# A change to a kernel

A Trainium2 kernel in Tile for eight cores. Each change is traced through the code before it is run; then its result is given, and at the end why.

## The inputs

From the reference program:

~~~python
D_MODEL = 2048
BATCH = 1
SEQ = 256
DEPTH = 1
MIX_WIDTH = D_MODEL
DA_WIDTH = MIX_WIDTH // 2
RW_WIDTH = MIX_WIDTH - DA_WIDTH
DA_HEADS = 8
DA_V_DIM = DA_WIDTH // DA_HEADS
DA_QK_DIM = DA_V_DIM // 2
RW_HEAD_SIZE = 64
RW_HEADS = RW_WIDTH // RW_HEAD_SIZE
RW_DECAY_LORA = 64
RW_A_LORA = 64
RW_GATE_LORA = 160
IN_COLS = 3 * DA_WIDTH + 3 * RW_WIDTH
Q_BLOCK = 128
N_GROUPS = 4
EXPERTS_PER_GROUP = 8
N_EXPERTS = N_GROUPS * EXPERTS_PER_GROUP
TOP_K_IN_GROUP = 2
D_EXPERT = 512
MOE_BLOCK = 128
NORM_EPS = 1e-6
LN_X_EPS = 64e-5
kernel_name = 'hybrid_diffattn_rwkv7_hmoe'
~~~

The reference program's inputs, by name, type and shape, before any split over the cores:

~~~text
x: bfloat16 [1, 256, 2048]
g_mix: bfloat16 [1, 2048]
w_in: bfloat16 [1, 2048, 6144]
w_out: bfloat16 [1, 2048, 2048]
da_lambda_q1: bfloat16 [1, 64]
da_lambda_k1: bfloat16 [1, 64]
da_lambda_q2: bfloat16 [1, 64]
da_lambda_k2: bfloat16 [1, 64]
da_subln_g: bfloat16 [1, 128]
rw_mu_x: bfloat16 [1, 3, 2048]
rw_mu_rkv: bfloat16 [1, 3, 1024]
rw_w0: bfloat16 [1, 1024]
rw_w1: bfloat16 [1, 2048, 64]
rw_w2: bfloat16 [1, 64, 1024]
rw_a0: bfloat16 [1, 1024]
rw_a1: bfloat16 [1, 2048, 64]
rw_a2: bfloat16 [1, 64, 1024]
rw_g1: bfloat16 [1, 2048, 160]
rw_g2: bfloat16 [1, 160, 1024]
rw_k_k: bfloat16 [1, 1024]
rw_k_a: bfloat16 [1, 1024]
rw_r_k: bfloat16 [1, 16, 64]
rw_ln_w: bfloat16 [1, 1024]
rw_ln_b: bfloat16 [1, 1024]
g_ffn: bfloat16 [1, 2048]
moe_w_group: bfloat16 [1, 2048, 4]
moe_b_group: bfloat16 [1, 4]
moe_w_expert: bfloat16 [1, 2048, 32]
moe_b_expert: bfloat16 [1, 4, 8]
moe_w_gate: bfloat16 [1, 32, 2048, 512]
moe_w_up: bfloat16 [1, 32, 2048, 512]
moe_w_down: bfloat16 [1, 32, 512, 2048]
g_final: bfloat16 [2048]
~~~

## The kernel

This version passes the check below. Parts that the changes do not touch are left out, as marked.

~~~python
import math
import numpy as np
import ml_dtypes
from concourse import mybir
import concourse.bass as bass
from concourse.masks import make_identity
BF = mybir.dt.bfloat16
F32 = mybir.dt.float32
F32R = mybir.dt.float32r
ALU = mybir.AluOpType
ACT = mybir.ActivationFunctionType
AX = mybir.AxisListType
GROUP = [list(range(8))]
DEPSYNC = mybir.DependencyInfo(mybir.DependencyClass.Sync, mybir.DependencyReason.DATA)
LAM_INIT = 0.8 - 0.6 * math.exp(0.0)
CH = 64
def input_shard_spec():
    E = ("core_a", "core_b", "hbm")
    return {
        "w_out": (None, None, E),
        "rw_w1": (None, None, E), "rw_a1": (None, None, E), "rw_g1": (None, None, E),
        "rw_w2": (None, None, E), "rw_a2": (None, None, E), "rw_g2": (None, None, E),
# ... lines 23 to 29 left out
    }
def _consts():
    p = np.arange(128)[:, None]
    f = np.arange(128)[None, :]
    same = (p // 64) == (f // 64)
# ... lines 35 to 53 left out
def kernel(tc, ins, outs):
    nc = tc.nc
    V, S, P, T, D = nc.vector, nc.scalar, nc.gpsimd, nc.tensor, nc.sync
# ... lines 57 to 60 left out
    with tc.sbuf_pool(name="keep", bufs=1) as kp, tc.sbuf_pool(name="ring", bufs=4) as ring:
# ... lines 62 to 65 left out
        def ps(shape=(128, 512), dt=F32, w="A"):
            n = int(np.prod(shape[1:]))
            full = pools[w].tile([128, 512 if dt == F32 else 1024], dt, tag="bank", name="bank")
            ap = full[0:shape[0], 0:n]
            if len(shape) == 3:
                ap = ap.rearrange("p (a b) -> p a b", a=shape[1])
            elif len(shape) == 4:
                ap = ap.rearrange("p (a b c) -> p a b c", a=shape[1], b=shape[2])
            return ap
        idb_t = kp.tile([128, 128], BF, name="idb_t")
        idf_t = kp.tile([128, 128], F32, name="idf_t")
# ... lines 77 to 82 left out
        K = 1024
        R2, R1 = 0, 28 * K
        xt = ep.tile([128, 2, 2048], BF, name="xt", offset=R1)
        for b in range(2):
            D.dma_start(out=xt[:, b], in_=ins["x"][0, b * 128:(b + 1) * 128, :])
        gm = wk.tile([128, 16], BF, name="gm")
        S.dma_start(out=gm[:], in_=ins["g_mix"][0].rearrange("(p k) -> p k", p=128))
        mux = wk.tile([128, 3, 16], BF, name="mux")
        S.dma_start(out=mux[:], in_=ins["rw_mu_x"][0].rearrange("m (p k) -> p m k", p=128))
        lr = ep.tile([128, 16 * 36], BF, name="lr", offset=R1 + 8 * K)
# ... lines 93 to 95 left out
        S.dma_start(out=l_w, in_=ins["rw_w1"][0].rearrange("(p k) c -> p k c", p=128))
        S.dma_start(out=l_a, in_=ins["rw_a1"][0].rearrange("(p k) c -> p k c", p=128))
        S.dma_start(out=l_g, in_=ins["rw_g1"][0].rearrange("(p k) c -> p k c", p=128))
        S.preload_act_table_set("natural_log_exp_and_others")
        win = {q: ep.tile([128, 16, 128], BF, name=f"win{q}", offset=(R1 + K * (22 + 4 * (q - 3)) if q > 2 else R2 + K * (16 + 4 * q))) for q in (3, 4, 5, 0, 1, 2)}
        def load_win(q):
            return D.dma_start(out=win[q][:], in_=ins["w_in"][0].rearrange("(p k) c -> p k c", p=128)[:, :, bass.ds(pid * 128 + 1024 * q, 128)])
        load_win(3)
        cb = kp.tile([128, cb_np.shape[1]], BF, name="cb")
        D.dma_start(out=cb[:], in_=cb_d[:, :])
        load_win(4)
        load_win(5)
        pr = wk.tile([16, 128], BF, name="pr")
        P.memset(pr[:], 0.0)
        def load_pr():
            P.dma_start(out=pr[0:3, :], in_=ins["rw_mu_rkv"][0])
            for i, n in enumerate(("rw_w0", "rw_a0", "rw_k_k", "rw_k_a", "rw_ln_w", "rw_ln_b")):
                P.dma_start(out=pr[3 + i:4 + i, :], in_=ins[n][0:1, :])
            P.dma_start(out=pr[9:10, :], in_=ins["rw_r_k"][0].rearrange("h n -> (h n)").rearrange("(o n) -> o n", o=1))
        w2w = kp.tile([128, 128], BF, name="w2w")
        w2a = kp.tile([128, 128], BF, name="w2a")
        g2 = kp.tile([128, 2, 128], BF, name="g2")
# ... lines 118 to 120 left out
        D.dma_start(out=w2w[0:64, :], in_=ins["rw_w2"][0])
        D.dma_start(out=w2a[64:128, :], in_=ins["rw_a2"][0])
        D.dma_start(out=g2[0:80], in_=ins["rw_g2"][0].rearrange("(p two) c -> p two c", two=2))
# ... lines 124 to 128 left out
        eps_t = kp.tile([128, 6], F32, name="eps_t")
# ... lines 130 to 132 left out
        ones_t = kp.tile([128, 128], F32, name="ones_t")
        V.memset(ones_t[:], 1.0)
        ones = ones_t[:]
        onesb_t = kp.tile([128, 128], BF, name="onesb_t")
        V.memset(onesb_t[:], 1.0)
        onesb = onesb_t[:]
        iot_t = kp.tile([128, 64], F32, name="iot_t")
        P.iota(iot_t[:], pattern=[[1, 64]], base=0, channel_multiplier=0, allow_small_or_imprecise_dtypes=True)
        iot = iot_t[:]
        rev_t = kp.tile([128, 8], F32, name="rev_t")
        V.tensor_scalar(rev_t[:], iot[:, 0:8], -1.0, 8.0, op0=ALU.mult, op1=ALU.add)
        rev8 = rev_t[:]
        estk_t = wk.tile([128, 64], F32, name="estk_t")
        rst_t = wk.tile([128, 4, 64], F32, name="rst_t")
# ... lines 147 to 149 left out
        sc = wk.tile([128, 257], F32, name="sc")
        V.memset(sc[:, 0:1], 0.0)
        raws = [wk.tile([128, 257], F32, name=f"raw{i}") for i in range(3)]
        for t_ in raws:
            V.memset(t_[:, 0:1], 0.0)
        zwa = wk.tile([128, 256], F32, name="zwa")
        zg = wk.tile([128, 2, 256], F32, name="zg")
        V.memset(zg[:], 0.0)
        LW = ep.tile([128, 16, 128], BF, name="LW", offset=R1 + 18 * K)
        P.memset(LW[:, :, 108:128], 0.0)
        ltmp = ep.tile([128, 16, 36], F32, name="ltmp", offset=R1 + 9728)
# ... lines 161 to 166 left out
        AZ, RZ, BZ, KZ, VZ, YZ = (wk.tile([128, 4, 2, CH], F32, name=n) for n in ("AZ", "RZ", "BZ", "KZ", "VZ", "YZ"))
        qz = wk.tile([128, 2, 256], F32, name="qz")
        kd = wk.tile([128, 256], F32, name="kd")
        vt = wk.tile([128, 2, 128], F32, name="vt")
        cfx = wk.tile([128, 3, 128], F32, name="cfx")
        P.tensor_copy(cfx[:, 1:3].rearrange("p a f -> p (a f)"), cb[:, 1280:1536])
        P.tensor_copy(cfx[:, 0], cb[:, 256:384])
        blk1, c1, c2 = cfx[:, 0], cfx[:, 1], cfx[:, 2]
        w2wf, w2af, g2f = (wk.tile(sh, F32, name=n) for n, sh in (("w2wf", [128, 128]), ("w2af", [128, 128]), ("g2f", [128, 2, 128])))
# ... lines 176 to 178 left out
        ENG = mybir.EngineType
        ms = tc.manual_schedule(engines={ENG.PE, ENG.Activation, ENG.DVE, ENG.Pool})
        ms.__enter__()
        gmf = wk.tile([128, 16], F32, name="gmf")
        V.tensor_copy(gmf[:], gm[:])
        XT = ep.tile([128, 16, 2, 256], BF, name="XT", offset=R2)
        ssx = wk.tile([128, 2], F32, name="ssx")
        junk = ep.tile([128, 2048], BF, name="junk", offset=R1 + 14 * K)
        def hilo(k, k4):
            kt = k4 * 4 + k
            S.activation(XT[:, kt, 0, :], pts[k4][:, k, :], ACT.Copy, scale=gmf[:, kt:kt + 1])
            V.scalar_tensor_tensor(XT[:, kt, 1, :], pts[k4][:, k, :], gmf[:, kt:kt + 1], XT[:, kt, 0, :], op0=ALU.mult, op1=ALU.subtract)
        def mm(pp, w, k0, k1):
            for kt in range(k0, k1):
                for hl in range(2):
                    T.matmul(pp, lhsT=w[:, kt, :], rhs=XT[:, kt, hl, :], start=(kt == 0 and hl == 0), stop=(kt == 15 and hl == 1))
# ... lines 195 to 206 left out
        pl = ps((128, 256))
        def mmo(pp, w, i0, i1):
            for i in range(i0, i1):
                kt = ko[i]
                for hl in range(2):
                    T.matmul(pp, lhsT=w[:, kt, :], rhs=XT[:, kt, hl, :], start=(i == 0 and hl == 0), stop=(i == 15 and hl == 1))
# ... lines 213 to 216 left out
        lnx = wk.tile([128, 2], F32, name="lnx")
        rsx = wk.tile([128, 2], F32, name="rsx")
        S.activation(lnx[:], ssx[:], ACT.Ln, bias=eps6, scale=1.0 / 2048)
        S.activation(rsx[:], lnx[:], ACT.Exp, scale=-0.5)
        dg = wk.tile([128, 2, 128], F32, name="dg")
        for b in range(2):
            V.tensor_scalar(dg[:, b, :], idf, rsx[:, b:b + 1], None, op0=ALU.mult)
        V.tensor_tensor(estk_t[:], idf[:, 0:64], idf[:, 64:128], op=ALU.add)
        estk = estk_t[:]
        prb = ps((128, 256))
        T.matmul(prb, lhsT=ones, rhs=dg[:].rearrange("p b c -> p (b c)"), start=True, stop=True)
        rbc = kp.tile([128, 256], F32, name="rbc")
        S.copy(rbc[:], prb)
        ppt = ps((128, 16), BF)
        T.transpose(ppt, pr[:], idb[0:16, 0:16])
        prm = kp.tile([128, 16], F32, name="prm")
        V.tensor_copy(prm[:], ppt)
        c_mu = [prm[:, i:i + 1] for i in range(3)]
        c_w0, c_a0 = prm[:, 3:4], prm[:, 4:5]
        c_kk, c_ka, c_lnw, c_lnb, c_rk = (prm[:, i:i + 1] for i in (5, 6, 7, 8, 9))
        omka = kp.tile([128, 1], F32, name="omka")
        V.tensor_scalar(omka[:], c_ka, -1.0, 1.0, op0=ALU.mult, op1=ALU.add)
        pp1 = ps((128, 256))
        V.tensor_tensor(sc[:, 1:257], pl, rbc[:], op=ALU.mult)
        pz = ps((128, 256))
        T.matmul(pz, lhsT=c1, rhs=sc[:, 1:257], start=True, stop=False)
        T.matmul(pz, lhsT=c2, rhs=sc[:, 0:256], start=False, stop=True)
        mm(pp1, win[4], 0, 16)
        zl = wk.tile([128, 256], F32, name="zl")
        ze = wk.tile([128, 256], F32, name="ze")
        V.tensor_scalar(ze[:], pz, -40.0, None, op0=ALU.max)
        V.tensor_scalar(ze[0:32, :], ze[0:32, :], 2.0, None, op0=ALU.mult)
        S.activation(ze[:], ze[:], ACT.Exp, scale=-1.0)
        S.copy(zl[32:64, :], pz[32:64, :])
        S.activation(ze[:], ze[:], ACT.Ln, bias=one_b)
        S.activation(zl[0:32, :], ze[0:32, :], ACT.Exp, scale=-1.0)
        S.activation(zl[64:96, :], ze[64:96, :], ACT.Exp, scale=-1.0)
        zl_done = V.tensor_scalar(zl[0:32, :], zl[0:32, :], 2.0, -1.0, op0=ALU.mult, op1=ALU.add)
        with tc.collective(replica_groups=GROUP, shared_outs=[zwa[:], zg[:]], sems=1) as cc:
            (recv,) = cc.sems
            inc = 0
            for dst, src in ((zwa[0:64, :], zl[0:8, :]), (zwa[64:128, :], zl[32:40, :]),
                             (zg[0:80, 0, :], zl[64:74, :]), (zg[0:80, 1, :], zl[74:84, :])):
                inc += cc.remote_dma_broadcast_einops(dst, src, remote_sem=recv, repeat="R p f -> S (R p) f")
            cc.wait_inc(recv, inc, acquire=[zwa[:], zg[:]])
        for t_ in (BZ, KZ, VZ, AZ, RZ):
            P.memset(t_[:], 0.0)
        P.memset(qz[:], 0.0)
        P.memset(YZ[:], 0.0)
        tc.add_manual_dep(load_win(1).ins, zl_done.ins.name, DEPSYNC, reason="the broadcast first")
        load_win(2)
        pr2 = wk.tile([4, 128], BF, name="pr2")
        V.memset(pr2[:], 0.0)
        D.dma_start(out=pr2[0:1, :], in_=ins["da_subln_g"][0:1, :])
        D.dma_start(out=pr2[1:3, :], in_=ins["g_ffn"][0].rearrange("(a n) -> a n", a=2))
        lamr = wk.tile([1, 4, 64], BF, name="lamr")
        for i, n in enumerate(("da_lambda_q1", "da_lambda_k1", "da_lambda_q2", "da_lambda_k2")):
            D.dma_start(out=lamr[:, i, :], in_=ins[n][0:1, :])
        alib = wk.tile([128, 256], F32, name="alib")
        D.dma_start(out=alib[:], in_=al_d[bass.ds(pid, 1)].rearrange("o p f -> (o p) f"))
        wo = kp.tile([128, 16, 256], BF, name="wo")
        D.dma_start(out=wo[:], in_=ins["w_out"][0].rearrange("(k p) c -> p k c", p=128))
        xs = kp.tile([128, 2, 256], BF, name="xs")
        D.dma_start(out=xs[:], in_=ins["x"][0].rearrange("(b p) c -> p b c", p=128)[:, :, bass.ds(pid * 256, 256)])
        wr = kp.tile([128, 2, 36], BF, name="wr")
        D.dma_start(out=wr[:, :, 0:4], in_=ins["moe_w_group"][0].rearrange("(a p) g -> p a g", p=128))
        D.dma_start(out=wr[:, :, 4:36], in_=ins["moe_w_expert"][0].rearrange("(a p) g -> p a g", p=128))
        grow = kp.tile([1, 512], BF, name="grow")
        D.dma_start(out=grow[:, 0:256], in_=ins["g_ffn"][0:1, :])
        D.dma_start(out=grow[:, 256:512], in_=ins["g_final"].rearrange("(o n) -> o n", o=1))
        brow = kp.tile([1, 36], BF, name="brow")
        D.dma_start(out=brow[:, 0:4], in_=ins["moe_b_group"][0:1, :])
        D.dma_start(out=brow[:, 4:36], in_=ins["moe_b_expert"][0].rearrange("g e -> (g e)").rearrange("(o n) -> o n", o=1))
        wdmas = []
        def load_piece(kind, e, pool):
            if kind == "d":
                w = pool.tile([128, 8192], BF, tag="w", name="w").rearrange("p (k c) -> p k c", k=4)
                src = ins["moe_w_down"][0, e].rearrange("(k p) c -> p k c", p=128)
                parts = [(w[:, q], src[:, q]) for q in range(4)]
            else:
                w = pool.tile([128, 8192], BF, tag="w", name="w").rearrange("p (k c) -> p k c", k=16)
                src = ins["moe_w_gate" if kind == "g" else "moe_w_up"][0, e].rearrange("(k p) c -> p k c", p=128)
                parts = [(w[:, 4 * q:4 * q + 4], src[:, 4 * q:4 * q + 4]) for q in range(4)]
            for o, i in parts:
                dm = D.dma_start(out=o, in_=i)
                if len(wdmas) >= 2:
                    tc.add_manual_dep(dm.ins, wdmas[-2].ins.name, DEPSYNC, reason="pace")
                wdmas.append(dm)
            return w
        wseq = {}
# ... lines 307 to 311 left out
        NRING = 4
        for o in order[:NRING]:
            wseq[o] = load_piece(*o, ring)
        def shifted(i, pp):
            raw = raws[i]
            V.tensor_tensor(raw[:, 1:257], pp, rbc[:], op=ALU.mult)
            df = wk.tile([128, 256], F32, name="df")
            V.tensor_tensor(df[:], raw[:, 0:256], raw[:, 1:257], op=ALU.subtract)
            o = wk.tile([128, 256], F32, name=f"rkv{i}")
            V.scalar_tensor_tensor(o[:], df[:], c_mu[i], raw[:, 1:257], op0=ALU.mult, op1=ALU.add)
            return o
        r_ = shifted(0, pr0)
        k_ = shifted(1, pp1)
        pp2 = ps((128, 256))
        mm(pp2, win[5], 0, 3)
        wk0 = wk
        wk = ep
        moff = [R1]
        m2off = [R2]
        def wt(name, shape=(128, 256), dt=F32, at=None):
            nb = int(np.prod(shape[1:])) * (2 if dt == BF else 4)
            nb = (nb + 31) // 32 * 32
            o = moff[0] if at is None else at
            if at is None:
                moff[0] += nb
            return wk.tile(list(shape), dt, name=name, offset=o)
        def wt2(name, shape=(128, 256), dt=F32):
            nb = (int(np.prod(shape[1:])) * (2 if dt == BF else 4) + 31) // 32 * 32
            m2off[0] += nb
            return wk.tile(list(shape), dt, name=name, offset=m2off[0] - nb)
        da = {}
        def da_steps():
            pq = ps((128, 256), w="D")
            for i in range(8):
                mm(pq, win[0], 2 * i, 2 * i + 2)
                yield
            for j in range(2):
                V.tensor_tensor(qz[64 * j:64 * j + 64, j, :], pq[64 * j:64 * j + 64, :], rbc[64 * j:64 * j + 64, :], op=ALU.mult)
            pk = ps((128, 256), w="D")
            for i in range(8):
                mm(pk, win[1], 2 * i, 2 * i + 2)
                yield
            V.tensor_tensor(kd[:], pk, rbc[:], op=ALU.mult)
            pv = ps((128, 2, 128), w="D")
            for b in range(2):
                for kt in range(16):
                    for hl in range(2):
                        T.matmul(pv[:, b], lhsT=XT[:, kt, hl, b * 128:(b + 1) * 128], rhs=win[2][:, kt, :], start=(kt == 0 and hl == 0), stop=(kt == 15 and hl == 1))
                    if kt % 4 == 3:
                        yield
            for b in range(2):
                V.tensor_scalar(vt[:, b], pv[:, b], rsx[:, b:b + 1], None, op0=ALU.mult)
            lam4 = wk0.tile([1, 2, 64], F32, name="lam4")
            V.tensor_tensor(lam4[:], lamr[:, 0::2, :], lamr[:, 1::2, :], op=ALU.mult)
            lams = wk0.tile([1, 2], F32, name="lams")
            V.tensor_reduce(lams[:], lam4[:], axis=AX.X, op=ALU.add)
            S.activation(lams[:], lams[:], ACT.Exp)
            lamn = wk0.tile([1, 1], F32, name="lamn")
            V.tensor_tensor(lamn[:], lams[:, 1:2], lams[:, 0:1], op=ALU.subtract)
            V.tensor_scalar(lamn[:], lamn[:], -LAM_INIT, None, op0=ALU.add)
            ppt2 = ps((128, 4), BF, w="D")
            T.transpose(ppt2, pr2[:], idb[0:4, 0:4])
            prm2 = kp.tile([128, 4], F32, name="prm2")
            V.tensor_copy(prm2[:], ppt2)
            da["prm2"] = prm2
            plm = ps((128, 1), w="D")
            T.matmul(plm, lhsT=ones[0:1, :], rhs=lamn[:], start=True, stop=True)
            nlam = wk0.tile([128, 1], F32, name="nlam")
            V.tensor_copy(nlam[:], plm)
            csub = wk0.tile([128, 1], F32, name="csub")
            V.tensor_scalar(csub[:], prm2[:, 0:1], 1.0 - LAM_INIT, None, op0=ALU.mult)
            yield
            aT = wt("aT", (128, 2, 256), at=da_off + 6144)
            smt = [wt(f"sm{qb}", (128, 2, 256), at=da_off + 2048 + 2048 * qb) for qb in range(2)]
            for qb in (1, 0):
                nk = 128 * (qb + 1)
                sm = smt[qb]
                mx = wk0.tile([128, 2], F32, name=f"mx{qb}")
                zz = wk0.tile([128, 2], F32, name=f"zz{qb}")
                for j in range(2):
                    psc = ps((128, 256), w="D")
                    T.matmul(psc[:, 0:nk], lhsT=qz[:, j, qb * 128:(qb + 1) * 128], rhs=kd[:, 0:nk], start=True, stop=True)
                    V.scalar_tensor_tensor(sm[:, j, 0:nk], psc[:, 0:nk], 0.125, alib[:, 256 - nk:256], op0=ALU.mult, op1=ALU.add)
                V.tensor_reduce(mx[:], sm[:, :, 0:nk], axis=AX.X, op=ALU.max, negate=True)
                for j in range(2):
                    S.activation(sm[:, j, 0:nk], sm[:, j, 0:nk], ACT.Exp, bias=mx[:, j:j + 1], accum_out=zz[:, j:j + 1])
                V.reciprocal(zz[:], zz[:])
                V.tensor_tensor(zz[:, 1:2], zz[:, 1:2], nlam[:], op=ALU.mult)
                V.tensor_scalar(sm[:, 0, 0:nk], sm[:, 0, 0:nk], zz[:, 0:1], None, op0=ALU.mult)
                V.scalar_tensor_tensor(sm[:, 0, 0:nk], sm[:, 1, 0:nk], zz[:, 1:2], sm[:, 0, 0:nk], op0=ALU.mult, op1=ALU.add)
                yield
            for qb in (1, 0):
                for kb in range(qb + 1):
                    pt = ps((128, 128), w="D")
                    T.transpose(pt, smt[qb][:, 0, kb * 128:(kb + 1) * 128], idf)
                    S.copy(aT[:, kb, qb * 128:(qb + 1) * 128], pt)
                yield
            po = ps((128, 256), w="D")
            T.matmul(po[:, 0:128], lhsT=vt[:, 0], rhs=aT[:, 0, 0:128], start=True, stop=True)
            T.matmul(po[:, 128:256], lhsT=vt[:, 0], rhs=aT[:, 0, 128:256], start=True, stop=False)
            T.matmul(po[:, 128:256], lhsT=vt[:, 1], rhs=aT[:, 1, 128:256], start=False, stop=True)
            oda, osq = wt("oda", at=da_off + 8192), wt("osq", at=da_off + 10240)
            S.copy(oda[:], po)
            V.tensor_tensor(osq[:], oda[:], oda[:], op=ALU.mult)
            yield
            pos = ps((128, 256), w="D")
            T.matmul(pos, lhsT=ones, rhs=osq[:], start=True, stop=True)
            S.activation(osq[:], pos, ACT.Ln, bias=eps6, scale=1.0 / 128)
            S.activation(osq[:], osq[:], ACT.Exp, scale=-0.5)
            V.scalar_tensor_tensor(oda[:], oda[:], csub[:], osq[:], op0=ALU.mult, op1=ALU.mult)
            odh = wk0.tile([128, 2, 256], BF, name="odh")
            S.copy(odh[:, 0], oda[:])
            V.tensor_tensor(odh[:, 1], oda[:], odh[:, 0], op=ALU.subtract)
            da["odh"] = odh
            OD = wt2("OD", (128, 8, 2, 256), BF)
            da["OD"] = OD
            with tc.collective(replica_groups=GROUP, shared_outs=[OD[:]], sems=1) as cc:
                (recv,) = cc.sems
                inc = cc.remote_dma_broadcast_einops(OD[:].rearrange("p r a f -> p r (a f)"), odh[:].rearrange("p a f -> p (a f)"),
                                                     remote_sem=recv, repeat="R p f -> S p R f")
                cc.wait_inc(recv, inc, acquire=[OD[:]])
            yield
        steps = da_steps()
        def fill(n):
            for _ in range(n):
                next(steps, None)
        kk, sq, rn = wt("kk"), wt("sq"), wt("rn")
        S.activation(sq[:], k_[:], ACT.Square, scale=c_kk)
        mm(pp2, win[5], 3, 7)
        pss = ps((128, 256))
        T.matmul(pss, lhsT=blk1, rhs=sq[:], start=True, stop=True)
        V.tensor_scalar(rn[:], pss, 1e-24, None, op0=ALU.max)
        S.activation(rn[:], rn[:], ACT.Ln)
        S.activation(rn[:], rn[:], ACT.Exp, scale=-0.5)
        V.scalar_tensor_tensor(kk[:], k_[:], c_kk, rn[:], op0=ALU.mult, op1=ALU.mult)
        mm(pp2, win[5], 7, 10)
        pwa = ps((128, 2, 256))
        T.matmul(pwa[:, 0], lhsT=w2wf[:], rhs=zwa[:], start=True, stop=True)
# ... lines 450 to 463 left out
        V.scalar_tensor_tensor(kke[:], kk[:], -1.0, e1[:], op0=ALU.mult, op1=ALU.mult)
        k2, bv = wt("k2"), wt("bv")
        P.tensor_tensor(bv[:], kk[:], av[:], op=ALU.mult)
        V.tensor_scalar(k2[:], av[:], c_ka, omka[:], op0=ALU.mult, op1=ALU.add)
        P.tensor_tensor(k2[:], k2[:], k_[:], op=ALU.mult)
        S.activation(ecl[:], cl[:], ACT.Exp)
        S.activation(encl[:], cl[:], ACT.Exp, scale=-1.0)
        def c4(ap):
            return ap.rearrange("p (c s) -> p c s", c=4)
        def f2(ap):
            return ap.rearrange("p h s -> p (h s)")
        hsl = [slice(0, 64), slice(64, 128)]
        AR = wt("AR", (128, 4, 2, CH))
        V.tensor_tensor(AR[:, :, 0], c4(kke[:]), c4(ecl[:]), op=ALU.mult)
        for h, sl in enumerate(hsl):
            V.tensor_tensor(BZ[sl, :, h, :], c4(bv[sl, :]), c4(encl[sl, :]), op=ALU.mult)
        V.tensor_tensor(AR[:, :, 1], c4(r_[:]), c4(ecl[:]), op=ALU.mult)
        for h, sl in enumerate(hsl):
            P.tensor_tensor(KZ[sl, :, h, :], c4(k2[sl, :]), c4(encl[sl, :]), op=ALU.mult)
        mm(pp2, win[5], 10, 16)
        v_ = shifted(2, pp2)
        fill(7)
        RBT, AKT, RKT = wt("RBT", (128, 4, 128)), wt("AKT", (128, 4, 128)), wt("RKT", (128, 4, 128))
        pB, pK = ps((128, 4, 2, 64)), ps((128, 4, 2, 64))
        def products(zt, pp):
            for c in range(4):
                T.matmul(pp[:, c].rearrange("p a t -> p (a t)"), lhsT=f2(zt[:, c]), rhs=AR[:, c].rearrange("p a t -> p (a t)"), start=True, stop=True)
        products(BZ, pB)
        def expand(eng, dst, src, mask, cs=slice(0, 4)):
            n = cs.stop - cs.start
            return eng.tensor_tensor(dst.rearrange("p c (h t) -> p c h t", h=2), src[:, cs].unsqueeze(2).to_broadcast([128, n, 2, 64]),
                                     mask.rearrange("p (h t) -> p h t", h=2).unsqueeze(1).to_broadcast([128, n, 2, 64]), op=ALU.mult)
        lev_off = moff[0]
        NTc = wt("NTc", (128, 4, 64))
        ntl = [wt(f"ntl{i}", (128, 4, 128), F32R if i else F32) for i in range(6)]
        expand(V, ntl[0][:], pB[:, :, 0], m_lev[0])
        S.copy(NTc[:], pB[:, :, 0])
        expand(V, ntl[1][:], pB[:, :, 0], m_lev[1])
        DG = wt("DG", (128, 4, 128), at=da_off)
        for i in range(2, 6):
            expand(P, ntl[i][:], NTc, m_lev[i])
        for c in range(4):
            P.tensor_scalar(DG[:, c], idf, ecl[:, 64 * c + 63:64 * c + 64], None, op0=ALU.mult)
        fill(1)
        products(KZ, pK)
        for h, sl in enumerate(hsl):
            S.copy(VZ[sl, :, h, :], c4(v_[sl, :]))
            S.copy(AZ[sl, :, h, :], AR[sl, :, 0])
            S.copy(RZ[sl, :, h, :], AR[sl, :, 1])
        idbc = idb.unsqueeze(1).to_broadcast([128, 2, 128])
        st = []
        for hf in range(2):
            cs = slice(2 * hf, 2 * hf + 2)
            TT = wt(f"TT0_{hf}", (128, 2, 128), F32R)
# ... lines 518 to 521 left out
            TM = wt(f"TM0_{hf}", (128, 2, 128), F32R)
            V.tensor_tensor(TM[:], pt, idbc, op=ALU.add)
            st.append([TT, TM])
        WW = [wt(f"WW{hf}", (128, 2, 128), F32R) for hf in range(2)]
        TTn = [wt(f"TT1_{hf}", (128, 2, 128), F32R) for hf in range(2)]
        TMn = [wt(f"TM1_{hf}", (128, 2, 128), F32R) for hf in range(2)]
        TTL = wt("TTL", (128, 4, 128))
        BT, KT = wt("BT", (128, 4, 128)), wt("KT", (128, 4, 128))
        XX, Vt = wt("XX", (128, 4, 192)), wt("Vt", (128, 4, 64), at=R1 + 2 * K)
        def side_dve(i):
            if i < 4:
                pp, a, dst = ((pK, 0, AKT), (pB, 1, RBT), (pK, 1, RKT))[i - 1]
                expand(V, dst[:], pp[:, :, a], m_si if a else m_su)
        def side(i):
            if i == 1:
                pvt = ps((128, 4, 64))
                for c in range(4):
                    T.matmul(pvt[:, c], lhsT=f2(VZ[:, c]), rhs=estk, start=True, stop=True)
                S.copy(Vt[:], pvt)
            elif i in (2, 3, 4):
                src, dst = ((AZ, XX[:, :, 64:192]), (BZ, BT[:]), (KZ, KT[:]))[i - 2]
                pt = ps((128, 4, 128))
                for c in range(4):
                    if src is AZ:
                        T.transpose(pt[:, c], f2(src[:, c]), idf)
                    else:
                        T.matmul(pt[:, c], lhsT=f2(src[:, c]), rhs=DG[:, c], start=True, stop=True)
                S.copy(dst, pt)
            if i == 2:
                pak = ps((128, 4, 64))
                for c in range(4):
                    T.matmul(pak[:, c], lhsT=AKT[:, c], rhs=Vt[:, c], start=True, stop=True)
                S.copy(XX[:, :, 0:64], pak)
        for i in range(1, 6):
            last = i == 5
            for hf in range(2):
# ... lines 558 to 560 left out
                V.tensor_tensor(WW[hf][:], pwm, idbc, op=ALU.add)
            fill(1)
            side_dve(i)
            for hf in range(2):
                TT, TM = st[hf]
                W = WW[hf]
# ... lines 567 to 569 left out
                if last:
                    (S.copy if hf else V.tensor_copy)(TTL[:, 2 * hf:2 * hf + 2], pt2)
                    continue
                pt1 = ps((128, 2, 128))
                for c in range(2):
                    T.matmul(pt1[:, c], lhsT=TT[:, c], rhs=W[:, c], start=True, stop=True)
                S.copy(TMn[hf][:], pt1)
                (S.copy if hf else V.tensor_copy)(TTn[hf][:], pt2)
                st[hf] = [TTn[hf], TMn[hf]]
                TTn[hf], TMn[hf] = TT, TM
            side(i)
            fill(2 if i < 5 else 1)
        fill(1)
        bo = sq
        bnv, gt = wt2("bnv"), wt2("gt")
        V.scalar_tensor_tensor(bo[:], k2[:], c_rk, r_[:], op0=ALU.mult, op1=ALU.mult)
        CG, AH, Bc = wt2("CG", (128, 4, 192)), wt2("AH", (128, 4, 256)), wt2("Bc", (128, 4, 64))
        Ss = [wt2(f"Ss{c}", (128, 64)) for c in range(3)]
        Yt = wt2("Yt", (128, 4, 64))
        for c in range(4):
            pcg = ps((128, 192))
            T.matmul(pcg, lhsT=TTL[:, c], rhs=XX[:, c], start=True, stop=True)
            (V.tensor_copy if c % 2 else S.copy)(CG[:, c], pcg)
        fill(1)
        pbo = ps((128, 256))
        T.matmul(pbo, lhsT=blk1, rhs=bo[:], start=True, stop=True)
        V.tensor_tensor(bnv[:], pbo, v_[:], op=ALU.mult)
        P.tensor_scalar(bnv[:], bnv[:], c_lnb, None, op0=ALU.add)
        for c in range(4):
            if c < 3:
                pb = ps((128, 64))
                T.matmul(pb, lhsT=KT[:, c], rhs=Vt[:, c], start=True, stop=False)
                T.matmul(pb, lhsT=BT[:, c], rhs=CG[:, c, 0:64], start=False, stop=True)
                S.copy((Bc[:, c] if c else Ss[0][:]), pb)
            if c:
                pah = ps((128, 2, 128))
                if c < 3:
                    T.matmul(pah[:, 0], lhsT=CG[:, c, 64:192], rhs=BT[:, c], start=True, stop=True)
                T.matmul(pah[:, 1], lhsT=CG[:, c, 64:192], rhs=RBT[:, c], start=True, stop=True)
                if c < 3:
                    V.tensor_tensor(AH[:, c, 0:128], pah[:, 0], DG[:, c], op=ALU.add)
                V.tensor_tensor(AH[:, c, 128:256], pah[:, 1], f2(RZ[:, c]), op=ALU.add)
        fill(2)
        for c in range(1, 3):
            pS = ps((128, 64))
            T.matmul(pS, lhsT=AH[:, c, 0:128], rhs=Ss[c - 1][:], start=True, stop=True)
            V.tensor_tensor(Ss[c][:], pS, Bc[:, c], op=ALU.add)
            if c == 1:
                pg = ps((128, 256))
                for q in range(2):
                    T.matmul(pg, lhsT=g2f[:, q], rhs=zg[:, q], start=(q == 0), stop=(q == 1))
                S.copy(gt[:], pg)
        for c in range(4):
            py = ps((128, 64))
            T.matmul(py, lhsT=RKT[:, c], rhs=Vt[:, c], start=True, stop=False)
            T.matmul(py, lhsT=RBT[:, c], rhs=CG[:, c, 0:64], start=False, stop=(c == 0))
            if c:
                T.matmul(py, lhsT=AH[:, c, 128:256], rhs=Ss[c - 1][:], start=False, stop=True)
            S.copy(Yt[:, c], py)
        fill(2)
        mn, vr = wt2("mn", (128, 4)), wt2("vr", (128, 4))
        yc, y2 = wt2("yc", (128, 4, 64)), wt2("y2", (128, 4, 64))
        V.tensor_reduce(mn[:], Yt[:], axis=AX.X, op=ALU.add)
        V.scalar_tensor_tensor(yc[:], mn[:].unsqueeze(2).to_broadcast([128, 4, 64]), -1.0 / 64, Yt[:], op0=ALU.mult, op1=ALU.add)
        V.tensor_tensor(y2[:], yc[:], yc[:], op=ALU.mult)
        V.tensor_reduce(vr[:], y2[:], axis=AX.X, op=ALU.add)
        S.activation(vr[:], vr[:], ACT.Ln, bias=eps_ln, scale=1.0 / 64)
        S.activation(vr[:], vr[:], ACT.Exp, scale=-0.5)
        for h, sl in enumerate(hsl):
            V.tensor_tensor(YZ[sl, :, h, :], yc[sl], vr[sl].unsqueeze(2).to_broadcast([64, 4, 64]), op=ALU.mult)
        fill(100)
        pyc = ps((128, 4, 64))
        for c in range(4):
            T.matmul(pyc[:, c], lhsT=f2(YZ[:, c]), rhs=estk, start=True, stop=True)
        orw, orh = wt2("orw"), wt2("orh", (128, 2, 256), BF)
        V.scalar_tensor_tensor(orw[:], pyc.rearrange("p c s -> p (c s)"), c_lnw, bnv[:], op0=ALU.mult, op1=ALU.add)
        V.tensor_tensor(orw[:], orw[:], gt[:], op=ALU.mult)
        S.copy(orh[:, 0], orw[:])
        V.tensor_tensor(orh[:, 1], orw[:], orh[:, 0], op=ALU.subtract)
        odh = da["odh"]
        ms.__exit__(None, None, None)
        OD = da["OD"]
        OR = wt("OR", (128, 8, 2, 256), BF, at=lev_off)
        with tc.collective(replica_groups=GROUP, shared_outs=[OR[:]], sems=1) as cc:
            (recv,) = cc.sems
            inc = cc.remote_dma_broadcast_einops(OR[:].rearrange("p r a f -> p r (a f)"), orh[:].rearrange("p a f -> p (a f)"),
                                                 remote_sem=recv, repeat="R p f -> S p R f")
            cc.wait_inc(recv, inc, acquire=[OR[:]])
        phs = [ps((128, 256), w="D") for b in range(2)]
        for src, i0 in ((OD, 0), (OR, 8)):
            for b in range(2):
                for i in range(8):
                    for hl in range(2):
                        T.matmul(phs[b], lhsT=src[:, i, hl, b * 128:(b + 1) * 128], rhs=wo[:, i0 + i, :],
                                 start=(i0 == 0 and i == 0 and hl == 0), stop=(i0 == 8 and i == 7 and hl == 1))
        hs = kp.tile([128, 2, 256], F32, name="hs")
        for b in range(2):
            V.tensor_tensor(hs[:, b], phs[b], xs[:, b], op=ALU.add)
        mid_cm.__exit__(None, None, None)
        wk_cm.__exit__(None, None, None)
        pD_cm.__exit__(None, None, None)
        pA_cm.__exit__(None, None, None)
        late_cm = tc.sbuf_pool(name="late", bufs=1, reuse_waits="tile")
        ring2_cm = tc.sbuf_pool(name="ring2", bufs=3, reuse_waits="tile")
        wk = late_cm.__enter__()
        def wt(name, shape=(128, 256), dt=F32):
            return wk.tile(list(shape), dt, name=name)
# ... lines 677 to 684 left out
        T.matmul(pgr, lhsT=onesb[0:1, :], rhs=grow[:], start=True, stop=True)
        gbc = kp.tile([128, 2, 256], F32, name="gbc")
        S.copy(gbc[:].rearrange("p a f -> p (a f)"), pgr)
        pbr = ps((128, 36))
        T.matmul(pbr, lhsT=onesb[0:1, :], rhs=brow[:], start=True, stop=True)
        bbc = kp.tile([128, 36], F32, name="bbc")
        S.copy(bbc[:], pbr)
        wrf = kp.tile([128, 2, 36], F32, name="wrf")
        for a in range(2):
            V.tensor_scalar(wrf[:, a], wr[:, a], da["prm2"][:, 1 + a:2 + a], None, op0=ALU.mult)
        pht = ps((128, 2, 2, 128))
        for b in range(2):
            for a in range(2):
                T.transpose(pht[:, a, b], hs[:, b, a * 128:(a + 1) * 128], idf)
        hT = wk.tile([128, 2, 256], F32, name="hT")
        S.copy(hT[:], pht.rearrange("p a b c -> p a (b c)"))
        lgs = wk.tile([128, 2, 37], F32, name="lgs")
        plg = ps((128, 2, 36))
# ... lines 703 to 706 left out
        hsq = wk.tile([128, 256], F32, name="hsq")
        for b in range(2):
            S.activation(hsq[:], hs[:, b], ACT.Square, accum_out=lgs[:, b, 36:37])
        hg = wk.tile([128, 2, 256], BF, name="hg")
        P.tensor_tensor(hg[:], hs[:], gbc[:, 0].unsqueeze(1).to_broadcast([128, 2, 256]), op=ALU.mult)
        LG = wk.tile([128, 8, 74], F32, name="LG")
        HA = wk.tile([128, 8, 512], BF, name="HA", tag="b8a")
        with tc.collective(replica_groups=GROUP, shared_outs=[LG[:]], sems=1) as cc:
            (recv,) = cc.sems
            inc = cc.remote_dma_broadcast_einops(LG[:], lgs[:].rearrange("p b f -> p (b f)"), remote_sem=recv, repeat="R p f -> S p R f")
            cc.wait_inc(recv, inc, acquire=[LG[:]])
        with tc.collective(replica_groups=GROUP, shared_outs=[HA[:]], sems=1) as cc:
            (recv,) = cc.sems
            inc = cc.remote_dma_broadcast_einops(HA[:], hg[:].rearrange("p b f -> p (b f)"), remote_sem=recv, repeat="R p f -> S p R f")
            cc.wait_inc(recv, inc, acquire=[HA[:]])
        lg = wt("lg", (128, 2, 37))
        V.tensor_reduce(lg[:].rearrange("p b f -> p (b f)"), LG[:].rearrange("p r f -> p f r"), axis=AX.X, op=ALU.add)
        rst2 = wt("rst2", (128, 2))
        S.activation(rst2[:].unsqueeze(2), lg[:, :, 36:37], ACT.Ln, bias=eps6, scale=1.0 / 2048)
        S.activation(rst2[:], rst2[:], ACT.Exp, scale=-0.5)
        le = wt("le", (128, 2, 36))
        for b in range(2):
            V.scalar_tensor_tensor(le[:, b], lg[:, b, 0:36], rst2[:, b:b + 1], bbc[:], op0=ALU.mult, op1=ALU.add)
        def bc(ap, n):
            return ap.unsqueeze(2).to_broadcast([128, 2, n])
        def first_argmax(x, n, nm):
            m, eq, m2 = wt(f"{nm}m", (128, 2)), wt(f"{nm}e", (128, 2, n)), wt(f"{nm}m2", (128, 2))
            V.tensor_reduce(m[:], x, axis=AX.X, op=ALU.max)
            V.tensor_tensor(eq[:], x, bc(m[:], n), op=ALU.is_equal)
            V.tensor_tensor(eq[:], eq[:], rev8[:, 0:n].unsqueeze(1).to_broadcast([128, 2, n]), op=ALU.mult)
            V.tensor_reduce(m2[:], eq[:], axis=AX.X, op=ALU.max)
            V.tensor_tensor(eq[:], eq[:], bc(m2[:], n), op=ALU.is_equal)
            return m, eq
# ... lines 740 to 743 left out
        zg4 = wt("zg4", (128, 2))
        V.tensor_reduce(zg4[:], ex4[:], axis=AX.X, op=ALU.add)
        sel = wt("sel", (128, 2, 8))
        selt = wt("selt", (128, 2, 8))
        for g in range(4):
            V.tensor_tensor((sel if g == 0 else selt)[:], le[:, :, 4 + 8 * g:12 + 8 * g], ohg[:, :, g:g + 1].to_broadcast([128, 2, 8]), op=ALU.mult)
            if g:
                V.tensor_tensor(sel[:], sel[:], selt[:], op=ALU.add)
# ... lines 752 to 778 left out
        T.matmul(prk[:, 0], lhsT=m_rank, rhs=Olb[:, 0], start=True, stop=True)
        T.matmul(prk[:, 1], lhsT=m_rank, rhs=Olb[:, 1], start=True, stop=False)
        T.matmul(prk[:, 1], lhsT=onesb, rhs=Olb[:, 0], start=False, stop=True)
        rk = wt("rk", (128, 2, 4))
        V.tensor_scalar(rk[:], Ol[:], -1000.0, 1000.0, op0=ALU.mult, op1=ALU.add)
        V.tensor_tensor(rk[:], rk[:], prk, op=ALU.add)
        Pg = wk.tile([128, 2, 4, 64], BF, name="Pg")
        Pw = wk.tile([128, 2, 4, 64], BF, name="Pw")
# ... lines 787 to 790 left out
        PT_ = wk.tile([128, 2, 256], BF, name="PT_")
        ppw = ps((128, 2, 2, 128), BF)
        for pr_ in range(2):
            for b in range(2):
                T.transpose(ppw[:, pr_, b], Pw[:, b, 2 * pr_:2 * pr_ + 2].rearrange("p e s -> p (e s)"), idb)
        S.copy(PT_[:], ppw.rearrange("p a b c -> p a (b c)"))
        XE = wk.tile([128, 16, 256], BF, name="XE", tag="b8b")
        for k2_ in range(8):
# ... lines 799 to 807 left out
        HD = wk.tile([128, 4, 4, 128], BF, name="HD")
        P.memset(HD[:], 0.0)
        DN = wk.tile([128, 2, 2048], BF, name="DN", tag="b8c")
        for pr_ in range(2):
            for e in (2 * pr_, 2 * pr_ + 1):
# ... lines 813 to 818 left out
                sg = wk.tile([128, 4, 64], F32, name=f"sg{e % 2}")
# ... lines 820 to 834 left out
        MO = wk.tile([128, 8, 2, 256], BF, name="MO")
# ... lines 836 to 841 left out
        MR = wk.tile([128, 8, 512], BF, name="MR", tag="b8c")
        with tc.collective(replica_groups=GROUP, shared_outs=[MR[:]], sems=1) as cc:
            (recv,) = cc.sems
            inc = cc.remote_dma_broadcast_einops(MR[:], MO[:].rearrange("p s b f -> p s (b f)"), remote_sem=recv, rearrange="R p S f -> S p R f")
            cc.wait_inc(recv, inc, acquire=[MR[:]])
        pf = ps((128, 2, 256))
        for r in range(8):
            T.matmul(pf.rearrange("p b f -> p (b f)"), lhsT=idb, rhs=MR[:, r], start=(r == 0), stop=(r == 7))
        yf = wk.tile([128, 2, 256], F32, name="yf")
        V.tensor_tensor(yf[:], pf, hs[:], op=ALU.add)
        fin = wk.tile([128, 260], F32, name="fin")
# ... lines 853 to 855 left out
        FA = wk.tile([128, 8, 258], F32, name="FA", tag="b8b")
        with tc.collective(replica_groups=GROUP, shared_outs=[FA[:]], sems=1) as cc:
            (recv,) = cc.sems
            inc = cc.remote_dma_broadcast_einops(FA[:], fin[:, 0:258], remote_sem=recv, repeat="R p f -> S p R f")
            cc.wait_inc(recv, inc, acquire=[FA[:]])
        fs = wt("fs", (128, 2))
        V.tensor_reduce(fs[:], FA[:, :, 256:258].rearrange("p r f -> p f r"), axis=AX.X, op=ALU.add)
        S.activation(fs[:], fs[:], ACT.Ln, bias=eps6, scale=1.0 / 2048)
        S.activation(fs[:], fs[:], ACT.Exp, scale=-0.5)
        OUT = wk.tile([128, 2, 8, 256], BF, name="OUT", tag="b8a")
# ... lines 866 to 876 left out
~~~

## The check

Each version is built for the chip and then run in the instruction-level simulator with its race detector on. The run must end, and the outputs must be finite and agree with the reference within bounds. A version can fail by a data race, a semaphore race, a deadlock, NaN or inf, wrong values, a read of memory that it has not written, or a refusal by the build. The simulator fills memory that was never written with NaN and refuses most reads of bytes that still belong to an earlier tile. Tile gives a tile its slot at its first write; tiles of one tag take their slots in the order in which the code first writes them, while other ready work may be reordered; a deadlock over slots is found when the kernel is built.

## Change 1, to the kernel above

~~~diff
--- before.py
+++ after.py
@@ -352,15 +352,6 @@
                 mm(pk, win[1], 2 * i, 2 * i + 2)
                 yield
             V.tensor_tensor(kd[:], pk, rbc[:], op=ALU.mult)
-            pv = ps((128, 2, 128), w="D")
-            for b in range(2):
-                for kt in range(16):
-                    for hl in range(2):
-                        T.matmul(pv[:, b], lhsT=XT[:, kt, hl, b * 128:(b + 1) * 128], rhs=win[2][:, kt, :], start=(kt == 0 and hl == 0), stop=(kt == 15 and hl == 1))
-                    if kt % 4 == 3:
-                        yield
-            for b in range(2):
-                V.tensor_scalar(vt[:, b], pv[:, b], rsx[:, b:b + 1], None, op0=ALU.mult)
             lam4 = wk0.tile([1, 2, 64], F32, name="lam4")
             V.tensor_tensor(lam4[:], lamr[:, 0::2, :], lamr[:, 1::2, :], op=ALU.mult)
             lams = wk0.tile([1, 2], F32, name="lams")
@@ -400,6 +391,15 @@
                 V.tensor_scalar(sm[:, 0, 0:nk], sm[:, 0, 0:nk], zz[:, 0:1], None, op0=ALU.mult)
                 V.scalar_tensor_tensor(sm[:, 0, 0:nk], sm[:, 1, 0:nk], zz[:, 1:2], sm[:, 0, 0:nk], op0=ALU.mult, op1=ALU.add)
                 yield
+            pv = ps((128, 2, 128), w="D")
+            for b in range(2):
+                for kt in range(16):
+                    for hl in range(2):
+                        T.matmul(pv[:, b], lhsT=XT[:, kt, hl, b * 128:(b + 1) * 128], rhs=win[2][:, kt, :], start=(kt == 0 and hl == 0), stop=(kt == 15 and hl == 1))
+                    if kt % 4 == 3:
+                        yield
+            for b in range(2):
+                V.tensor_scalar(vt[:, b], pv[:, b], rsx[:, b:b + 1], None, op0=ALU.mult)
             for qb in (1, 0):
                 for kb in range(qb + 1):
                     pt = ps((128, 128), w="D")
@@ -423,13 +423,6 @@
             S.copy(odh[:, 0], oda[:])
             V.tensor_tensor(odh[:, 1], oda[:], odh[:, 0], op=ALU.subtract)
             da["odh"] = odh
-            OD = wt2("OD", (128, 8, 2, 256), BF)
-            da["OD"] = OD
-            with tc.collective(replica_groups=GROUP, shared_outs=[OD[:]], sems=1) as cc:
-                (recv,) = cc.sems
-                inc = cc.remote_dma_broadcast_einops(OD[:].rearrange("p r a f -> p r (a f)"), odh[:].rearrange("p a f -> p (a f)"),
-                                                     remote_sem=recv, repeat="R p f -> S p R f")
-                cc.wait_inc(recv, inc, acquire=[OD[:]])
             yield
         steps = da_steps()
         def fill(n):
@@ -578,29 +571,22 @@
                 st[hf] = [TTn[hf], TMn[hf]]
                 TTn[hf], TMn[hf] = TT, TM
             side(i)
-            fill(2 if i < 5 else 1)
-        fill(1)
-        bo = sq
-        bnv, gt = wt2("bnv"), wt2("gt")
-        V.scalar_tensor_tensor(bo[:], k2[:], c_rk, r_[:], op0=ALU.mult, op1=ALU.mult)
+            fill(1)
+        m2off[0] = R2 + 16 * K
         CG, AH, Bc = wt2("CG", (128, 4, 192)), wt2("AH", (128, 4, 256)), wt2("Bc", (128, 4, 64))
-        Ss = [wt2(f"Ss{c}", (128, 64)) for c in range(3)]
-        Yt = wt2("Yt", (128, 4, 64))
+        m2off[0] = R2
         for c in range(4):
             pcg = ps((128, 192))
             T.matmul(pcg, lhsT=TTL[:, c], rhs=XX[:, c], start=True, stop=True)
             (V.tensor_copy if c % 2 else S.copy)(CG[:, c], pcg)
-        fill(1)
-        pbo = ps((128, 256))
-        T.matmul(pbo, lhsT=blk1, rhs=bo[:], start=True, stop=True)
-        V.tensor_tensor(bnv[:], pbo, v_[:], op=ALU.mult)
-        P.tensor_scalar(bnv[:], bnv[:], c_lnb, None, op0=ALU.add)
+        fill(2)
+        Sb = wt("Sb", (128, 64), at=R1)
         for c in range(4):
             if c < 3:
                 pb = ps((128, 64))
                 T.matmul(pb, lhsT=KT[:, c], rhs=Vt[:, c], start=True, stop=False)
                 T.matmul(pb, lhsT=BT[:, c], rhs=CG[:, c, 0:64], start=False, stop=True)
-                S.copy((Bc[:, c] if c else Ss[0][:]), pb)
+                S.copy((Bc[:, c] if c else Sb[:]), pb)
             if c:
                 pah = ps((128, 2, 128))
                 if c < 3:
@@ -609,35 +595,47 @@
                 if c < 3:
                     V.tensor_tensor(AH[:, c, 0:128], pah[:, 0], DG[:, c], op=ALU.add)
                 V.tensor_tensor(AH[:, c, 128:256], pah[:, 1], f2(RZ[:, c]), op=ALU.add)
-        fill(2)
+        fill(9)
+        bo = sq
+        bnv, gt = wt2("bnv"), wt2("gt")
+        V.scalar_tensor_tensor(bo[:], k2[:], c_rk, r_[:], op0=ALU.mult, op1=ALU.mult)
+        Ss = [Sb] + [wt2(f"Ss{c}", (128, 64)) for c in (1, 2)]
+        Yt = wt2("Yt", (128, 4, 64))
+        pys = []
+        def y_first(c):
+            py = ps((128, 64), w="A" if c < 2 else "D")
+            T.matmul(py, lhsT=RKT[:, c], rhs=Vt[:, c], start=True, stop=False)
+            T.matmul(py, lhsT=RBT[:, c], rhs=CG[:, c, 0:64], start=False, stop=(c == 0))
+            pys.append(py)
         for c in range(1, 3):
             pS = ps((128, 64))
             T.matmul(pS, lhsT=AH[:, c, 0:128], rhs=Ss[c - 1][:], start=True, stop=True)
             V.tensor_tensor(Ss[c][:], pS, Bc[:, c], op=ALU.add)
-            if c == 1:
-                pg = ps((128, 256))
-                for q in range(2):
-                    T.matmul(pg, lhsT=g2f[:, q], rhs=zg[:, q], start=(q == 0), stop=(q == 1))
-                S.copy(gt[:], pg)
+            y_first(2 * c - 2)
+            y_first(2 * c - 1)
         for c in range(4):
-            py = ps((128, 64))
-            T.matmul(py, lhsT=RKT[:, c], rhs=Vt[:, c], start=True, stop=False)
-            T.matmul(py, lhsT=RBT[:, c], rhs=CG[:, c, 0:64], start=False, stop=(c == 0))
             if c:
-                T.matmul(py, lhsT=AH[:, c, 128:256], rhs=Ss[c - 1][:], start=False, stop=True)
-            S.copy(Yt[:, c], py)
-        fill(2)
+                T.matmul(pys[c], lhsT=AH[:, c, 128:256], rhs=Ss[c - 1][:], start=False, stop=True)
+            (V.tensor_copy if c % 2 else S.copy)(Yt[:, c], pys[c])
+        pbo = ps((128, 256))
+        T.matmul(pbo, lhsT=blk1, rhs=bo[:], start=True, stop=True)
+        pg = ps((128, 256))
+        for q in range(2):
+            T.matmul(pg, lhsT=g2f[:, q], rhs=zg[:, q], start=(q == 0), stop=(q == 1))
+        S.copy(gt[:], pg)
         mn, vr = wt2("mn", (128, 4)), wt2("vr", (128, 4))
         yc, y2 = wt2("yc", (128, 4, 64)), wt2("y2", (128, 4, 64))
         V.tensor_reduce(mn[:], Yt[:], axis=AX.X, op=ALU.add)
         V.scalar_tensor_tensor(yc[:], mn[:].unsqueeze(2).to_broadcast([128, 4, 64]), -1.0 / 64, Yt[:], op0=ALU.mult, op1=ALU.add)
-        V.tensor_tensor(y2[:], yc[:], yc[:], op=ALU.mult)
-        V.tensor_reduce(vr[:], y2[:], axis=AX.X, op=ALU.add)
+        for c in range(4):
+            S.activation(y2[:, c], yc[:, c], ACT.Square, accum_out=vr[:, c:c + 1])
+        V.tensor_tensor(bnv[:], pbo, v_[:], op=ALU.mult)
         S.activation(vr[:], vr[:], ACT.Ln, bias=eps_ln, scale=1.0 / 64)
         S.activation(vr[:], vr[:], ACT.Exp, scale=-0.5)
+        P.tensor_scalar(bnv[:], bnv[:], c_lnb, None, op0=ALU.add)
+        fill(3)
         for h, sl in enumerate(hsl):
             V.tensor_tensor(YZ[sl, :, h, :], yc[sl], vr[sl].unsqueeze(2).to_broadcast([64, 4, 64]), op=ALU.mult)
-        fill(100)
         pyc = ps((128, 4, 64))
         for c in range(4):
             T.matmul(pyc[:, c], lhsT=f2(YZ[:, c]), rhs=estk, start=True, stop=True)
@@ -646,22 +644,28 @@
         V.tensor_tensor(orw[:], orw[:], gt[:], op=ALU.mult)
         S.copy(orh[:, 0], orw[:])
         V.tensor_tensor(orh[:, 1], orw[:], orh[:, 0], op=ALU.subtract)
-        odh = da["odh"]
-        ms.__exit__(None, None, None)
-        OD = da["OD"]
         OR = wt("OR", (128, 8, 2, 256), BF, at=lev_off)
         with tc.collective(replica_groups=GROUP, shared_outs=[OR[:]], sems=1) as cc:
             (recv,) = cc.sems
             inc = cc.remote_dma_broadcast_einops(OR[:].rearrange("p r a f -> p r (a f)"), orh[:].rearrange("p a f -> p (a f)"),
                                                  remote_sem=recv, repeat="R p f -> S p R f")
+            fill(100)
             cc.wait_inc(recv, inc, acquire=[OR[:]])
+        OD = wt2("OD", (128, 8, 2, 256), BF)
+        odh = da["odh"]
+        with tc.collective(replica_groups=GROUP, shared_outs=[OD[:]], sems=1) as cc:
+            (recv,) = cc.sems
+            inc = cc.remote_dma_broadcast_einops(OD[:].rearrange("p r a f -> p r (a f)"), odh[:].rearrange("p a f -> p (a f)"),
+                                                 remote_sem=recv, repeat="R p f -> S p R f")
+            cc.wait_inc(recv, inc, acquire=[OD[:]])
+        ms.__exit__(None, None, None)
         phs = [ps((128, 256), w="D") for b in range(2)]
-        for src, i0 in ((OD, 0), (OR, 8)):
+        for src, i0 in ((OR, 8), (OD, 0)):
             for b in range(2):
                 for i in range(8):
                     for hl in range(2):
                         T.matmul(phs[b], lhsT=src[:, i, hl, b * 128:(b + 1) * 128], rhs=wo[:, i0 + i, :],
-                                 start=(i0 == 0 and i == 0 and hl == 0), stop=(i0 == 8 and i == 7 and hl == 1))
+                                 start=(i0 == 8 and i == 0 and hl == 0), stop=(i0 == 0 and i == 7 and hl == 1))
         hs = kp.tile([128, 2, 256], F32, name="hs")
         for b in range(2):
             V.tensor_tensor(hs[:, b], phs[b], xs[:, b], op=ALU.add)
~~~

### Trace

1. The diff, in order.
- The `pv` block (D bank, `vt`) moves behind the two softmax trips.
- The `OD` tile and its collective leave `da_steps`.
- The loop over `i` now does `fill(1)` at its end. `CG`, `AH`, `Bc` are placed from R2+16K, then `m2off` is set back to R2.
- `Ss[0]` becomes `Sb` at R1. `fill(2)` replaces the `pbo` part there.
- After `AH` come `fill(9)`, then `bo`, `bnv`, `gt`, `Ss`, `Yt`. `y_first` opens four `py` banks early, two in A and two in D.
- `pbo` and `pg` move after `Yt`. `vr` comes from `accum_out`, and `fill(3)` stands before `YZ`.
- `OR` is sent before `OD`, both inside the manual schedule. The final projection starts with `OR`.

2. Count of the generator's yields in the new order: `pq` 1 to 8, `pk` 9 to 16, lambda 17, softmax 18 and 19, `pv` 20 to 27, transposes 28 and 29, `po` 30, `odh` 31. Count of the fills: 7, then 1, giving 8; five trips of two give 18; `fill(2)` gives 20; `fill(9)` gives 29; `fill(3)` makes calls 30, 31 and 32, the last of which ends the generator. `fill(100)` therefore emits nothing inside the `OR` collective, and `da["odh"]` exists before it is read.

3. Do `CG`, `AH`, `Bc` overwrite live bytes? Their sizes are 3072 + 4096 + 1024 = 8192, so they cover R2+16K to R2+24K. That is `win[0]` and `win[1]` (4K each). Their last reads are in calls 8 and 16, and the first `CG` copy follows call 18. `win[2]` at R2+24K is still needed for `pv` and is not touched.

4. Do the tiles from R2 overwrite `XT` too early? `XT` is 16·2·256·2 = 16384 bytes and its last read is in call 27. `bnv` and everything after it are written after call 29. Sizes: `bnv` and `gt` 2048, two `Ss` 512, `Yt` 1024, `mn` and `vr` 64, `yc` and `y2` 2048, `orw` and `orh` 2048: 7744. `OD` adds 8192, so the top is 15936, below 16384 and below `CG`.

5. `Sb` at R1 takes 256 bytes of the former `kk` (R1 to R1+1K). The printed reads of `kk`, for `kke` and `bv`, lie well before. `sq`, which is `bo`, starts at R1+1K, and `Vt` at R1+2K, so neither meets it. `Sb` is written at c = 0 of the `pb` loop and read in `pS` for c = 1. `Ss[1]` and `Ss[2]` are each written by the add before their readers. Index 3 is not used.

6. Can the PSUM slots deadlock? At the `y_first` calls, `pv` has been read into `vt` (call 28) and the transposes' banks have been copied by `S.copy`. So D holds only `pys[2]` and `pys[3]`. The passing `phs` line needs two D banks live at once, so two exist. `fill(3)` asks for `po` only after all four `Yt` copies. In A, `pys[0]`, `pys[1]` and the second `pS` make three. The earlier `pB`, `pK` and one working bank also had to be live together, so three exist. `pbo`, `pg` and `pyc` are again at most three.

7. Do the open groups spoil each other? Each `ps` call takes a whole 2 KiB bank, and the Trainium skill's PSUM page limits the clearing by a group's first matmul to its own bank and the quadrants written. Four `py` groups in four banks cannot clear each other. `pys[0]` stops at its second matmul; c = 1 to 3 receive the third with `start=False`. In `pv`, group b = 0 is finished before b = 1 starts, and nothing adds to it afterwards.

8. `vr`: four `Square` activations write `vr[:, 0..3]`, one column per chunk, all before the `Ln`. The sum over 64 columns is that of the former reduce. `yc` is fully written before. `bnv` is written by V from `pbo` (one PSUM operand), then adjusted by GpSimd in SBUF only, then read into `orw`. GpSimd gets no PSUM operand.

9. The moved `vt`: `po` reads it in call 30, after both `vt[:, b]` writes in call 28. The softmax reads `qz`, `kd`, `nlam`, `alib`, all written before call 18.

10. Does `bo` still find `k2`? Formerly it was issued after call 23, before the first `aT` write. Now it is issued after call 29, by which time `sm` and `aT` have been written at `da_off+2048` to `da_off+8192`. If `k2` lay there, the new tile and the late reader would conflict. The line that sets `da_off` is left out, as are the tiles allocated just before `k2`, so the address cannot be formed. This stays open as a risk. `r_` is in the older pool and is not affected.

11. Collectives. `OR` occupies 8K at `lev_off`, over `NTc` and the `ntl` tiles, whose users finished with the loop. Each collective takes its own `recv` and waits for its own `inc`. Every core issues `OR` then `OD` in the same code order, so no crossed wait between cores appears. `OD` was already issued inside the manual schedule.

12. Projection: the pairs are `OR` with `wo[8..15]` and `OD` with `wo[0..7]`. `start` falls at `i0 == 8, i == 0, hl == 0`, which is now first, and `stop` at `i0 == 0, i == 7, hl == 1`, which is last. Each `phs[b]` has one start and one stop in its own bank, and the sum is the same.

13. Weighing. The reuse of `XT` and the windows closes by the yield count, 29 after `fill(9)` against 27 needed. The banks close by the `Yt` copies before `fill(3)`. The riskiest new access is the late read of `k2` in `bo`, whose closing line is left out; no printed line shows an overlap. The riskiest access that does close is the first write over `XT`, closed by `fill(9)`. The forecast is a pass, with real doubt left by step 10.

Verdict before the run: it passes the check (chance of passing: 60 in 100).

### Result

The version passed the check.

## Why change 1 passed

A near version deadlocked:

~~~text
concourse.bass_interp.DeadlockException: Deadlock detected!
Tile Ss1_1017 (needed by I-1022, InstTensorTensor from kernel.py::613) is waiting for a slot of tag 'offset=2048 bytes=256 bufs=1 align_bytes=32' of pool 'mid' (bufs=1); live tiles on the bytes of that tag's free slots: XT_231.
Tile Yt_1019 (needed by I-1038, InstTensorCopy from kernel.py::619) is waiting for a slot of tag 'offset=2560 bytes=1024 bufs=1 align_bytes=32' of pool 'mid' (bufs=1); live tiles on the bytes of that tag's free slots: XT_231.
If tiles on the same bytes must be live at the same time, give one of them other bytes, for example with offset= or a larger ring window.
[cut]
~~~

From that version to this one:

~~~diff
--- before.py
+++ after.py
@@ -596,5 +596,5 @@
                     V.tensor_tensor(AH[:, c, 0:128], pah[:, 0], DG[:, c], op=ALU.add)
                 V.tensor_tensor(AH[:, c, 128:256], pah[:, 1], f2(RZ[:, c]), op=ALU.add)
-        fill(6)
+        fill(9)
         bo = sq
         bnv, gt = wt2("bnv"), wt2("gt")
~~~

It could most easily have broken where the tiles placed from R2 reuse the bytes of `XT`. `m2off[0] = R2` puts `bnv` at 0, `gt` at 1024, `Ss1` at 2048, `Ss2` at 2304 and `Yt` at 2560, all inside the 16384 bytes of `XT`. The last reads of `XT` are the `pv` matmuls for b = 1, kt 12 to 15, issued in call 27 of the generator. The earlier fills make 20 calls, so `fill(9)` reaches 29 and those reads precede the first write from R2.

The near version had `fill(6)` and stopped at call 26. Call 27 then came from `fill(3)`, written after the `Ss` adds and the `Yt` copies. Its message names exactly `Ss1` at offset 2048 and `Yt` at 2560 waiting while `XT_231` is live. Under `manual_schedule` the PE likely keeps the written order, so the matmuls reading `Ss[1]` stand ahead of the ones that would free `XT`: a cycle.

The rule, from the message, is that a tile on another live tile's bytes waits until that tile is released. Here the order in the code lets the release come first. The build finds this deadlock, so the near version never yields a program for the chip.

The trace in hindsight. The forecast was right. Steps 2 and 4 decided it: 20 calls before `fill(9)`, 29 after, last `XT` read in call 27, and a top of 15936 below 16384. Recounted, these hold, as do the sizes in steps 3 to 5. Step 10 rested on the left-out `da_off`; the pass makes a blocking overlap of `k2` with the softmax tiles unlikely, though its address is still not printed. Step 11's claim that the `ntl` users "finished with the loop" leans on left-out matmul lines in that loop; the pass met no fault there. Step 13 ranked the `k2` read above the `XT` reuse, but the near run shows the `XT` reuse was the place that actually broke.

To carry over. When new tiles are laid over a buffer that a generator still reads, count its yields against the fills and check that the call with the last read is issued before the first write; here three fewer calls deadlocked.
